# A change to a kernel

A Trainium2 kernel in raw Bass. Each change is traced through the code before it is run; then its result is given, and at the end why.

## The inputs

From the reference program:

~~~python
D_MODEL = 1024
BATCH = 1
SEQ = 512
DEPTH = 1
HEAD_DIM = 64
MIX_WIDTH = D_MODEL
FOX_WIDTH = MIX_WIDTH // 2
NSA_WIDTH = MIX_WIDTH - FOX_WIDTH
FOX_HEADS = FOX_WIDTH // HEAD_DIM
NSA_HEADS = NSA_WIDTH // HEAD_DIM
NSA_KV_HEADS = 2
NSA_GROUP = NSA_HEADS // NSA_KV_HEADS
NSA_KV_WIDTH = NSA_KV_HEADS * HEAD_DIM
Q_BLOCK = 128
CMP_BLOCK = 32
CMP_STRIDE = 16
CMP_HIDDEN = 2 * HEAD_DIM
SLC_BLOCK = 64
N_SELECT = 16
WINDOW = 512
ROPE_THETA = 10000.0
RMS_EPS = 1e-6
SLC_RATIO = SLC_BLOCK // CMP_STRIDE
CMP_PAD_LEFT = CMP_BLOCK // CMP_STRIDE - 1
N_OVERLAP = (SLC_BLOCK + CMP_BLOCK) // CMP_STRIDE - 1
IN_SPLITS = (FOX_WIDTH, FOX_WIDTH, FOX_WIDTH, FOX_HEADS, FOX_WIDTH,
             NSA_WIDTH, NSA_KV_WIDTH, NSA_KV_WIDTH, NSA_KV_WIDTH, NSA_KV_WIDTH,
             NSA_KV_WIDTH, NSA_KV_WIDTH, 3 * NSA_HEADS, NSA_WIDTH)
IN_WIDTH = 4 * FOX_WIDTH + FOX_HEADS + 2 * NSA_WIDTH + 6 * NSA_KV_WIDTH + 3 * NSA_HEADS
kernel_name = 'hybrid_fox_nsa_block'
def setup_inputs(seed: int = 0) -> dict:
    key = jax.random.key(seed)
    ks = jax.random.split(key, 16)
    f32 = jnp.float32
    def nrm(k, shape, fan_in):
        return jax.random.normal(k, shape, f32) * (fan_in ** -0.5)
    flat = CMP_BLOCK * HEAD_DIM
    return {
        'x': jax.random.normal(ks[0], (BATCH, SEQ, D_MODEL), f32),
        'c': jax.random.normal(ks[1], (BATCH, D_MODEL), f32),
        'g_pre': 1.0 + 0.05 * jax.random.normal(ks[2], (DEPTH, D_MODEL), f32),
        'g_post': 1.0 + 0.05 * jax.random.normal(ks[3], (DEPTH, D_MODEL), f32),
        'w_ada': nrm(ks[4], (DEPTH, D_MODEL, 3 * D_MODEL), D_MODEL),
        'b_ada': 0.01 * jax.random.normal(ks[5], (DEPTH, 3 * D_MODEL), f32),
        'w_in': nrm(ks[6], (DEPTH, D_MODEL, IN_WIDTH), D_MODEL),
        'b_forget': jax.random.uniform(ks[7], (DEPTH, FOX_HEADS), f32, 3.0, 6.0),
        'w_cmp_k1': nrm(ks[8], (DEPTH, flat, CMP_HIDDEN), flat),
        'w_cmp_k2': nrm(ks[9], (DEPTH, CMP_HIDDEN, HEAD_DIM), CMP_HIDDEN),
        'w_cmp_v1': nrm(ks[10], (DEPTH, flat, CMP_HIDDEN), flat),
        'w_cmp_v2': nrm(ks[11], (DEPTH, CMP_HIDDEN, HEAD_DIM), CMP_HIDDEN),
        'pe_cmp_k': 0.1 * jax.random.normal(ks[12], (DEPTH, CMP_BLOCK, HEAD_DIM), f32),
        'pe_cmp_v': 0.1 * jax.random.normal(ks[13], (DEPTH, CMP_BLOCK, HEAD_DIM), f32),
        'w_out': nrm(ks[14], (DEPTH, MIX_WIDTH, D_MODEL), MIX_WIDTH),
    }
def setup_inputs(seed=0):
    import zlib
    import numpy as np
    out = dict(_drawn_inputs(seed))
    spreads = {}
    factors = {'b_ada': 4.216, 'pe_cmp_k': 8.0, 'pe_cmp_v': 3.267}
    for name, (base, spread) in spreads.items():
        noise = np.random.default_rng([zlib.crc32(name.encode()), seed]).standard_normal(out[name].shape)
        drawn = base * np.exp(spread * noise) if base else spread * noise
        out[name] = jnp.asarray(drawn.astype(out[name].dtype))
    for name, factor in factors.items():
        out[name] = (out[name] * factor).astype(out[name].dtype)
    return out
~~~

## The kernel

This version passes the check below. Parts that the changes do not touch are left out, as marked.

~~~python
from contextlib import ExitStack
import concourse.bass as bass
from concourse import mybir
F32 = mybir.dt.float32
R32 = mybir.dt.float32r
ALU = mybir.AluOpType
ACT = mybir.ActivationFunctionType
AX_X = mybir.AxisListType.X
P = 128
SEQ = 512
DM = 1024
HD = 64
NT = SEQ // P
KD = DM // P
FOX_W = DM // 2
FOX_H = FOX_W // HD
NSA_H = FOX_H
KV_W = 2 * HD
CMP_BLOCK, CMP_STRIDE = 32, 16
NCMP = (SEQ - CMP_BLOCK) // CMP_STRIDE + 1
NC = NCMP + 1
KC = CMP_BLOCK * HD // P
EPS = 1e-6
NEG = -1.0e30
QSCALE = HD ** -0.5
C_FQ, C_FK, C_FV, C_FF = 0, FOX_W, 2 * FOX_W, 3 * FOX_W
C_FZ = C_FF + FOX_H
C_NQ = C_FZ + FOX_W
C_KC = C_NQ + FOX_W
C_VC, C_KS, C_VS, C_KW, C_VW = (C_KC + i * KV_W for i in range(1, 6))
C_NG = C_KC + 6 * KV_W
C_NZ = C_NG + 3 * NSA_H
R_C, R_GPRE, R_ADA, R_GPOST, R_PEK, R_PEV, R_END = 0, 8, 16, 40, 48, 64, 80
K_ID, K_MASK, K_CMASK, K_SEL, K_END = 0, 128, 256, 256 + NT * NC, 256 + NT * NC + 8
ORDER = [0, 1, 4, 2, 5, 3, 6, 7]
PLACE = {p: k for k, p in enumerate(ORDER)}
PROLOGUE = [("vecsT", 0)] + [("ada", n) for n in range(16)] + [("xT", d) for d in range(KD)] + [
    ("vsw", 0), ("vsw", 1), ("ffng", 0), ("kc", 0), ("ffT", 0),
    ("fv", 0), ("fv", 1), ("fv", 2), ("fv", 3), ("fq", 0), ("fk", 0)]
FILL = [
    [("fq", 1), ("fk", 1)], [("fz", 0), ("ks", 0)],
    [("nq", 0), ("vc", 0)], [("fz", 1), ("kw", 0)],
    [("hidk", 0), ("kc2", 0)], [("Sc", 0), ("hidv", 0), ("vc2", 0)], [("PcT", 0), ("nz", 0)], [("fq", 2), ("fk", 2)],
    [("nq", 1)], [("fz", 2)],
    [("Sc", 1), ("gate", 0)], [("PcT", 1), ("nz", 1)], [("fq", 3)], [("fk", 3)],
    [("nq", 2), ("gate", 1)], [("fz", 3)],
    [("Sc", 2), ("gate", 2)], [("PcT", 2), ("nz", 2)], [("nq", 3)], [("gate", 3), ("gate", 4)],
    [("Sc", 3), ("gate", 5)], [("PcT", 3), ("nz", 3)], [("gate", 6)], [("gate", 7)],
]
JOBS = PROLOGUE + [j for f in FILL for j in f]
JOB = {j: n for n, j in enumerate(JOBS)}
READERS = dict(vecsT="D", ada="D", xT="AD", vsw="AD", ffng="AD", kc="AD", ffT="D", fv="AD", fq="AD",
               fk="AD", fz="AD", vc="A", hidk="AD", hidv="AD", kc2="AD", vc2="AD", ks="AD", nq="AD",
               kw="AD", nz="AD", Sc="D", PcT="AD", gate="AD")
def emptied(who, n):
    return sum(who in READERS[k] for k, _ in JOBS[:n + 1])
NRAW, NSPLIT = 4, 4
def units_of(job):
    kind, i = job
    if kind == "vsw":
        return [("vs", 0), ("vw", 0)] if i == 0 else []
    if kind == "fv":
        return [("fv", i), ("fv", i + 1)] if i in (0, 2) else []
    if kind in ("hidk", "hidv"):
        return [(kind, 0), (kind, 1)]
    if kind in ("ada", "ffng", "kc", "fq", "fk", "fz", "vc", "ks", "nq", "kw", "nz", "gate"):
        return [job]
    return []
UNITS = [u for j in JOBS for u in units_of(j)] + [("wo", k) for k in range(KD)]
UNIT = {u: n for n, u in enumerate(UNITS)}
DIRECT = ("ada", "hidk", "hidv")
PREP = [u for u in UNITS if u[0] not in DIRECT]
SPLIT = [u for u in PREP if u[0] != "gate"]
SPLITN = {u: n for n, u in enumerate(SPLIT)}
TWO = ("ffng", "nq", "nz")
def dmas_of(u):
    return 2 if u[0] in TWO or (u[0] == "wo" and ORDER[u[1]] >= KD // 2) else 1
def landed(n):
    return 16 * sum(dmas_of(UNITS[m]) for m in range(n % NRAW, n + 1, NRAW))
JOB_OF = {u: JOB[j] for j in JOBS for u in units_of(j)}
JOB_OF["fv", 0], JOB_OF["fv", 1] = JOB["fv", 1], JOB["fv", 1]
JOB_OF["fv", 2], JOB_OF["fv", 3] = JOB["fv", 3], JOB["fv", 3]
JOB_OF["vs", 0], JOB_OF["vw", 0] = JOB["vsw", 1], JOB["vsw", 1]
ROPED = [j for j in JOBS if j[0] in ("kc", "ks", "kw", "nq")]
ROPEN = {j: n for n, j in enumerate(ROPED)}
def rope_at(job):
    return SPLIT[SPLITN[job] + (1 if job == ("nq", 3) else 2)]
MIDJOB = [("hidk", 0), ("hidv", 0)]
def prep_after():
    out, nxt, gate = {}, 0, 0
    for n, j in enumerate(JOBS):
        out[j] = []
        if j[0] == "xT" and j[1] % 2 == 0 or n < JOB["xT", 0]:
            continue
        while ("gate", gate) in JOB and n >= JOB["gate", gate] - 2:
            if any(PREP.index(rope_at(r)) < PREP.index(("gate", gate)) and JOB[r] > n for r in ROPED):
                break
            if gate >= 2 and JOB["gate", gate - 2] > n:
                break
            out[j].append(("gate", gate))
            gate += 1
        while nxt < len(SPLIT):
            u = SPLIT[nxt]
            if j[0] == "xT" and SPLITN[u] > j[1] // 2:
                break
            freed = [UNITS[r] for r in range(UNIT[u] - NRAW + 1)]
            if any(f[0] in DIRECT and JOB_OF[f] > n or f[0] == "gate" and f[1] >= gate for f in freed):
                break
            if SPLITN[u] >= NSPLIT:
                before = SPLIT[SPLITN[u] - NSPLIT]
                if before[0] == "wo" or JOB_OF[before] > n:
                    break
            out[j].append(u)
            nxt += 1
    return out, SPLIT[nxt:]
PREP_AFTER, PREP_LAST = prep_after()
INST = [(p, a, b) for p in ORDER for a in range(2) for b in ((None,) if p < 4 else (0, 1))]
NI = len(INST)
LAST_H = JOB["nz", 3]
Y_SPLIT = {22: (0, 1, 2), 23: (3, 4), 24: (5,), 25: (6, 7)}
LAST_STEP = [max(s for s, i in enumerate(INST) if i[0] == p) for p in ORDER]
QT = [(3, 0, 0, 512), (2, 1, 0, 384), (0, 1, 384, 128), (1, 2, 0, 256)]
POFF = {q: g * 512 + c for q, g, c, _ in QT}
PTG = [[(0, 0)], [(1, 0), (3, 384)], [(2, 0)]]
PTW = [512, 512, 256]
def head_of(s):
    p, a, _ = INST[s]
    return 2 * p + a
def heads_before(s):
    p, a, _ = INST[s]
    return 2 * PLACE[p] + a
def first_of_head(s):
    return INST[s][2] in (None, 0)
def last_of_head(s):
    return INST[s][2] in (None, 1)
def hybrid_layer_kernel(nc, x, c, g_pre, g_post, w_ada, b_ada, w_in, b_forget, w_cmp_k1, w_cmp_k2,
                        w_cmp_v1, w_cmp_v2, pe_cmp_k, pe_cmp_v, w_out, rope, consts, out):
    with ExitStack() as ctx:
        def sb(name, shape, dt=F32, scope=None):
            return (scope or ctx).enter_context(nc.sbuf_tensor(name, shape, dt))
        def sem(name):
            return ctx.enter_context(nc.semaphore(name))
        bank = [ctx.enter_context(nc.psum_tensor(f"bank{i}", [P, 512], F32)) for i in range(8)]
        S_BANK, PT_BANK, Y_BANK, PJ_BANK = bank[0:3], bank[3:5], bank[5], bank[6:8]
        hT_hi = sb("hT_hi", [P, KD, SEQ], R32)
        hT_lo = sb("hT_lo", [P, KD, SEQ], R32)
        raw = sb("raw", [P, NRAW, KD, P])
        w_hi = sb("w_hi", [P, NSPLIT, KD, P], R32)
        w_lo = sb("w_lo", [P, NSPLIT, KD, P], R32)
        nk_hi = sb("nk_hi", [P, 2, SEQ], R32)
        nk_lo = sb("nk_lo", [P, 2, SEQ], R32)
        cs = sb("cs", [P, 2, SEQ])
        t_sb = sb("t_sb", [P, SEQ])
        t_swap = sb("t_swap", [P, SEQ])
        t_rope = sb("t_rope", [P, SEQ])
        vn = sb("vn", [P, NT, 4, 2, HD], R32)
        prob = sb("prob", [P, 2, 1280])
        pt_hi = sb("pt_hi", [P, 3, 512], R32)
        pt_lo = sb("pt_lo", [P, 3, 512], R32)
        sz = sb("sz", [P, 2, SEQ])
        kon = sb("kon", [P, K_END])
# ... lines 162 to 198 left out
        ctx.enter_context(nc.sbuf_tensor("hold", [P, NT, DM], F32))
        with ExitStack() as ffs:
            fz = sb("ff_z", [8, SEQ], F32, ffs)
            fe = sb("ff_e", [8, SEQ], F32, ffs)
            fc = sb("ff_c", [8, SEQ], F32, ffs)
# ... lines 204 to 207 left out
        with ExitStack() as cmp:
            U = sb("U", [P, 2, SEQ], F32, cmp)
            B = sb("B", [P, KC, 2, NCMP], F32, cmp)
        gsum = sb("gsum", [P, 2, P])
        raw_landed = [sem(f"raw_landed{i}") for i in range(NRAW)]
        raw_used, hi_done, split_done, wo_used = (sem(n) for n in ("raw_used", "hi_done", "split_done", "wo_used"))
        gate_prod, gate_sum = sem("gate_prod"), sem("gate_sum")
# ... lines 215 to 237 left out
        def _(sp):
            w_in_k = w_in.rearrange("(k p) n -> p k n", p=P)
            w_ada_k = w_ada.rearrange("(k p) n -> p k n", p=P)
            first_col = dict(vs=C_VS, vw=C_VW, kc=C_KC, vc=C_VC, ks=C_KS, kw=C_KW)
            tile_col = dict(fv=C_FV, fq=C_FQ, fk=C_FK, fz=C_FZ)
            def pieces(kind, i, dst):
                if kind == "ada":
                    return [(dst, w_ada_k[:, :, i * P:(i + 1) * P])]
                if kind == "gate":
                    return [(dst, w_ada_k[:, :, 2 * DM + i * P:2 * DM + (i + 1) * P])]
                if kind in ("hidk", "hidv"):
                    w1 = (w_cmp_k1 if kind == "hidk" else w_cmp_v1).rearrange("(k p) n -> p k n", p=P)
                    return [(dst, w1[:, 8 * i:8 * i + 8, :])]
                if kind == "ffng":
                    return [(dst[:, :, 0:8], w_in_k[:, :, C_FF:C_FF + 8]),
                            (dst[:, :, 8:32], w_in_k[:, :, C_NG:C_NG + 24])]
                if kind in ("nq", "nz"):
                    c0 = (C_NQ if kind == "nq" else C_NZ) + i * HD
                    return [(dst[:, :, 0:HD], w_in_k[:, :, c0:c0 + HD]),
                            (dst[:, :, HD:P], w_in_k[:, :, c0 + 4 * HD:c0 + 5 * HD])]
# ... lines 258 to 272 left out
            sp.dma_start(kon[:, :], consts).then_inc(kon_in, 16)
            for n, (kind, i) in enumerate(UNITS):
                if n >= NRAW:
                    before = UNITS[n - NRAW]
                    if before in MIDJOB:
                        sp.wait_ge(raw_used, MIDJOB.index(before) + 1)
                    elif before[0] in DIRECT:
                        sp.wait_ge(pj_ready, JOB_OF[before] + 1)
                    elif before[0] == "gate":
                        sp.wait_ge(gate_sum, before[1] + 1)
                    else:
                        sp.wait_ge(split_done, SPLITN[before] + 1)
                for dst, src in pieces(kind, i, raw[:, n % NRAW, :, :]):
                    sp.dma_start(dst, src).then_inc(raw_landed[n % NRAW], 16)
            sp.wait_ge(s_ready, 3 * NI)
            for m in range(NT):
# ... lines 289 to 294 left out
        def _(pool):
            own = [0]
            def link(ins):
                own[0] += 1
                ins.then_inc(pool_own, 1)
                pool.wait_ge(pool_own, own[0])
# ... lines 301 to 308 left out
            pool.wait_ge(var_done, 1)
            pool.tensor_tensor(rstd[:, 0:NT], ssq[:, 0:NT], mhalf[:, 0:NT], ALU.pow).then_inc(rstd_done, 1)
            def prepare(u):
                src = raw[:, UNIT[u] % NRAW, :, :]
                if u[0] == "gate":
                    pool.wait_ge(raw_landed[UNIT[u] % NRAW], landed(UNIT[u]))
                    pool.tensor_tensor(src, src, silc[:, 0, :].unsqueeze(2).to_broadcast([P, KD, P]), ALU.mult)\
                        .then_inc(gate_prod, 1)
                    return
                n = SPLITN[u]
                w = 32 if u[0] == "ffng" else P
                pool.wait_ge(hi_done, n + 1)
                pool.tensor_tensor(w_lo[:, n % NSPLIT, :, 0:w], src[:, :, 0:w],
                                   w_hi[:, n % NSPLIT, :, 0:w].bitcast(F32), ALU.subtract).then_inc(split_done, 1)
            def rope_rest(job):
                n = ROPEN[job]
                kind, i = job
                pool.wait_ge(t_swapped, 64 * (n + 1))
                pool.wait_ge(pj_dve, emptied("D", JOB[job]))
                link(pool.tensor_tensor(t_swap[:, :], t_swap[:, :], cs[:, 1, :], ALU.mult))
                if kind == "kc":
                    pool.tensor_tensor(t_rope[:, :], t_rope[:, :], t_swap[:, :], ALU.add).then_inc(rope_done, 1)
                    return
                link(pool.tensor_tensor(t_rope[:, :], t_rope[:, :], t_swap[:, :], ALU.add))
                if kind == "nq":
                    k = PLACE[4 + i]
                    pool.wait_ge(s_ready, 3 * (LAST_STEP[k - 2] + 1))
                    hi, lo = qk_hi[:, k % 2, 0, :], qk_lo[:, k % 2, 0, :]
                else:
                    b = 0 if kind == "ks" else 1
                    hi, lo = nk_hi[:, b, :], nk_lo[:, b, :]
                link(pool.tensor_copy(hi, t_rope[:, :]))
                pool.tensor_tensor(lo, t_rope[:, :], hi.bitcast(F32), ALU.subtract).then_inc(rope_done, 1)
            def blocks(which):
                row = R_PEK if which == 0 else R_PEV
                pool.wait_ge(u_moved, 64 * (which + 1))
                if which:
                    pool.wait_ge(pj_ready, JOB["hidk", 0] + 1)
                for g in range(2):
                    src = bass.AP(tensor=U, offset=g * SEQ,
                                  ap=[[2 * SEQ, P], [2, KC], [CMP_STRIDE, NCMP]])
                    pe = vecsT[:, row:row + KC].unsqueeze(2).to_broadcast([P, KC, NCMP])
                    pool.tensor_tensor(B[:, :, g, :], src, pe, ALU.add).then_inc(b_done, 1)
            pool.wait_ge(rope_in, 16)
            pool.wait_ge(pj_dve, 1)
            for u in PREP:
                prepare(u)
                for job in ROPED:
                    if u == rope_at(job):
                        rope_rest(job)
                if u == ("kw", 0):
                    blocks(0)
                if u == ("nz", 0):
                    blocks(1)
            for m in range(NT):
                pool.wait_ge(ovar_done, m + 1)
                pool.tensor_tensor(rstd[:, m:m + 1], ssq[:, 2 * m:2 * m + 1], mhalf[:, 0:1], ALU.pow)\
                    .then_inc(orstd_done, 1)
        @block.scalar
        def _(act):
            for m in range(NT):
                act.dma_start(x_sb[:, m, :], x[m * P:(m + 1) * P, :]).then_inc(x_in[m], 16)
            act.dma_start(cs[:, :, :], rope).then_inc(rope_in, 16)
            act.dma_start(bf[:, :], b_forget.rearrange("o h -> h o")).then_inc(small_in, 16)
            act.dma_start(w2k[:, 0, :], w_cmp_k2).then_inc(small_in, 16)
            act.dma_start(w2k[:, 1, :], w_cmp_k2).then_inc(small_in, 16)
            act.dma_start(w2v[:, :], w_cmp_v2).then_inc(small_in, 16)
            act.wait_ge(pj_dve, 1)
            act.activation(silc[:, 1, :], vecsT[:, R_C:R_C + KD], ACT.Tanh, scale=0.5).then_inc(tanhc_done, 1)
            for m in range(NT):
                act.wait_ge(x_in[m], 16)
                if m:
                    act.wait_ge(sq_done, m)
                act.activation(prob[:, 0, 0:DM], x_sb[:, m, :], ACT.Square,
                               accum_out=ssq[:, m:m + 1]).then_inc(sq_done, 1)
            def move_u(which, src):
                for g in range(2):
                    rows = src[g * HD:(g + 1) * HD, :]
                    act.dma_start(U[0:HD, g, :], rows).then_inc(u_moved, 16)
                    act.dma_start(U[HD:P, g, 0:SEQ - 1], rows[:, 1:SEQ]).then_inc(u_moved, 16)
            t_jobs = [j for j in JOBS if j[0] in ("kc", "ks", "kw", "nq", "vc")]
            def evac(job):
                n = JOB[job]
                kind, i = job
                src = PJ_BANK[n % 2]
                if "A" not in READERS[kind]:
                    return
                act.wait_ge(pj_ready, n + 1)
                if kind == "xT":
                    act.wait_ge(mod_done, 1)
                    act.activation(hT_hi[:, i, :], src[:, :], ACT.Identity, bias=mod[:, i:i + 1],
                                   scale=amul[:, i:i + 1]).then_inc(pj_act, 1)
                elif kind == "vsw":
                    act.activation(vn[:, 2 * i:2 * i + 2, :, 0, :], src[:, :].rearrange("p (m h d) -> p m h d", m=2, h=4),
                                   ACT.Copy).then_inc(pj_act, 1)
                elif kind == "fv":
                    half, m2 = i // 2, i % 2
                    act.activation(vf[:, 2 * m2:2 * m2 + 2, 4 * half:4 * half + 4, 0, :],
                                   src[:, :].rearrange("p (m h d) -> p m h d", m=2, h=4), ACT.Copy).then_inc(pj_act, 1)
                elif kind in ("fq", "fk"):
                    k = PLACE[i]
                    if k >= 2:
                        act.wait_ge(s_ready, 3 * (LAST_STEP[k - 2] + 1))
                    w = 0 if kind == "fq" else 1
                    act.activation(qk_hi[:, k % 2, w, :], src[:, :], ACT.Copy,
                                   scale=QSCALE if w == 0 else 1.0).then_inc(pj_act, 1)
                elif kind == "ffng":
                    act.activation(gates[:, :, :], src[:, 0:NT * 32].rearrange("p (m n) -> p m n", m=NT)[:, :, 8:32],
                                   ACT.Tanh, scale=0.5).then_inc(pj_act, 1)
                elif kind in ("kc", "ks", "kw", "nq", "vc"):
                    k = t_jobs.index(job)
                    before = t_jobs[:k]
                    if before:
                        act.wait_ge(t_swapped, 64 * sum(j[0] != "vc" for j in before))
                        if ("vc", 0) in before:
                            act.wait_ge(u_moved, 128)
                    act.activation(t_sb[:, :], src[:, :], ACT.Copy,
                                   scale=QSCALE if kind == "nq" else 1.0)\
                       .then_inc(pj_act, 1)
                    act.wait_ge(pj_act, emptied("A", n))
                    if kind == "vc":
                        act.wait_ge(b_done, 2)
                        move_u(1, t_sb)
                    else:
                        r = ROPEN[job]
                        if r:
                            act.wait_ge(rope_done, r)
                        for q in range(4):
                            act.dma_start(t_swap[32 * q:32 * q + 32, :],
                                          t_sb[32 * (q ^ 1):32 * (q ^ 1) + 32, :]).then_inc(t_swapped, 16)
                elif kind in ("fz", "nz"):
                    k = PLACE[i if kind == "fz" else 4 + i]
                    if k >= 2:
                        act.wait_ge(y_final, 2 * (k - 1))
                    act.activation(sz[:, k % 2, :], src[:, :], ACT.Tanh, scale=0.5).then_inc(pj_act, 1)
                elif kind in ("hidk", "hidv"):
                    act.wait_ge(fills_done, 7)
                    if kind == "hidv":
                        act.wait_ge(pj_ready, JOB["kc2", 0] + 1)
                    act.activation(hid[:, :, 0:NCMP], src[:, 0:2 * NCMP].rearrange("p (g n) -> p g n", g=2),
                                   ACT.Tanh, scale=0.5).then_inc(pj_act, 1)
# ... lines 450 to 456 left out
                elif kind == "PcT":
                    if i:
                        act.wait_ge(y_ready, 2 * i)
                    act.activation(pcT[:, 0, :], src[0:2 * NC, :], ACT.Copy).then_inc(pj_act, 1)
                elif kind == "gate":
                    act.activation(gg[:, i * P:(i + 1) * P], src[:, P:2 * P], ACT.Copy).then_inc(pj_act, 1)
            def after(job):
                kind, i = job
                if kind == "kc":
                    act.wait_ge(rope_done, 1)
# ... lines 467 to 481 left out
            def exps(s):
                for k, (q, g, col, n) in enumerate(QT):
                    if col == 0:
                        act.wait_ge(max_done, 3 * s + g + 1)
                    if k == 0 and s >= 2:
                        act.wait_ge(pt_ready, 3 * (s - 2) + 3)
                    if k == 0 and s >= 2:
                        act.wait_ge(p_ready, s - 1)
                    last = act.activation(prob[:, s % 2, POFF[q]:POFF[q] + n], S_BANK[g][:, col:col + n], ACT.Exp,
# ... lines 491 to 494 left out
            def pt_copy(s, j):
                n = 3 * s + j
                act.wait_ge(pt_ready, n + 1)
                if n >= 3:
                    act.wait_ge(pv_done, n - 2)
                act.activation(pt_hi[:, j, 0:PTW[j]], PT_BANK[n % 2][:, 0:PTW[j]], ACT.Copy).then_inc(pt_hi_done, 1)
            def y_bottom(s):
                _, a, b = INST[s]
                h = head_of(s)
                if b is None:
                    act.wait_ge(pv_done, 3 * s + 3)
                else:
                    act.wait_ge(y_ready, h - FOX_H + 1)
                act.activation(ybot[HD * a:HD * a + HD, :], Y_BANK[HD:P, :], ACT.Copy).then_inc(ybot_done, 1)
            def y_high(k):
                t = ORDER[k]
                act.wait_ge(pj_ready, LAST_H + 1)
                act.wait_ge(y_final, 2 * k + 2)
                act.activation(hT_hi[:, t, :], y32[:, t, :], ACT.Copy).then_inc(yh_done, 1)
            for s in range(NI + 2):
# ... lines 515 to 517 left out
                if s < NI:
                    exps(s)
                if s >= 2 and last_of_head(s - 2):
                    y_bottom(s - 2)
                for j in FILL[s] if s < NI else []:
# ... lines 523 to 525 left out
                if s == 0:
                    after(("kc", 0))
                for k in Y_SPLIT.get(s, ()):
                    y_high(k)
                if 1 <= s <= NI:
# ... lines 531 to 538 left out
        def _(dve):
            own = [0]
            def link(ins):
                own[0] += 1
                ins.then_inc(dve_own, 1)
                dve.wait_ge(dve_own, own[0])
# ... lines 545 to 547 left out
            dve.tensor_copy(sel_r[:, :], kon[:, K_SEL:K_SEL + 8]).then_inc(consts_done, 1)
            def evac(job):
                n = JOB[job]
                kind, i = job
                src = PJ_BANK[n % 2]
                if "D" not in READERS[kind]:
                    return
                dve.wait_ge(pj_ready, n + 1)
                if "A" in READERS[kind]:
                    dve.wait_ge(pj_act, emptied("A", n))
                def low(dst, hi, frm, scale=1.0):
                    dve.scalar_tensor_tensor(dst, frm, scale, hi.bitcast(F32), ALU.mult, ALU.subtract)\
                       .then_inc(pj_dve, 1)
                if kind == "vecsT":
# ... lines 562 to 564 left out
                    link(dve.scalar_tensor_tensor(silc[:, 0, :], silc[:, 1, :], 1.0, vecsT[:, R_C:R_C + KD],
                                                  ALU.add, ALU.mult))
                    dve.tensor_scalar(silc[:, 0, :], silc[:, 0, :], 0.5, None, ALU.mult).then_inc(silc_done, 1)
                    dve.wait_ge(sq_done, NT)
                    dve.tensor_scalar(ssq[:, 0:NT], ssq[:, 0:NT], 1.0 / DM, EPS, ALU.mult, ALU.add).then_inc(var_done, 1)
                    dve.wait_ge(rstd_done, 1)
                    for m in range(NT):
                        dve.tensor_scalar(x_sb[:, m, :], x_sb[:, m, :], rstd[:, m:m + 1], None, ALU.mult)\
                           .then_inc(xn_done, 1)
                elif kind == "ada":
# ... lines 575 to 587 left out
                    dve.wait_ge(mod_done, 1)
                elif kind == "xT":
                    link(dve.tensor_scalar(t_rope[:, :], src[:, :], amul[:, i:i + 1], mod[:, i:i + 1],
                                           ALU.mult, ALU.add))
# ... lines 592 to 598 left out
                elif kind == "fv":
                    half, m2 = i // 2, i % 2
                    v = vf[:, 2 * m2:2 * m2 + 2, 4 * half:4 * half + 4, :, :]
                    dve.tensor_tensor(v[:, :, :, 1, :], src[:, :].rearrange("p (m h d) -> p m h d", m=2, h=4),
                                      v[:, :, :, 0, :].bitcast(F32), ALU.subtract).then_inc(pj_dve, 1)
                elif kind in ("fq", "fk"):
                    w = 0 if kind == "fq" else 1
                    k = PLACE[i]
                    low(qk_lo[:, k % 2, w, :], qk_hi[:, k % 2, w, :], src[:, :], QSCALE if w == 0 else 1.0)
                elif kind == "ffng":
                    dve.tensor_copy(ffc[:, :, :], src[:, 0:NT * 32].rearrange("p (m n) -> p m n", m=NT)[:, :, 0:8])\
                       .then_inc(pj_dve, 1)
                    dve.tensor_scalar(gates[:, :, :], gates[:, :, :], 1.0, 0.5, ALU.add, ALU.mult).then_inc(gates_done, 1)
                elif kind in ("kc", "ks", "kw", "nq"):
                    r = ROPEN[job]
                    dve.wait_ge(rope_in, 16)
                    if r:
                        dve.wait_ge(rope_done, r)
                    if r == 1:
                        dve.wait_ge(u_moved, 64)
                    dve.scalar_tensor_tensor(t_rope[:, :], src[:, :], QSCALE if kind == "nq" else 1.0, cs[:, 0, :],
                                             ALU.mult, ALU.mult).then_inc(pj_dve, 1)
                elif kind == "ffT":
                    dve.wait_ge(small_in, 64)
                    dve.wait_ge(fills_done, 7)
                    dve.tensor_scalar(fz[:, :], src[0:8, :], bf[:, 0:1], None, ALU.add).then_inc(pj_dve, 1)
                    dve.wait_ge(pj_dve, emptied("D", n))
                    dve.scalar_tensor_tensor(fe[:, :], fz[:, :], -1.0, fz[:, :], ALU.mult, ALU.max).then_inc(ff_abs, 1)
                    dve.wait_ge(ff_ln, 1)
                    link(dve.scalar_tensor_tensor(fz[:, :], fz[:, :], 0.0, fe[:, :], ALU.min, ALU.subtract))
                    dve.tensor_tensor_scan(fc[:, :], fo[:, :], fz[:, :], 0.0, ALU.mult, ALU.add).then_inc(ff_cum, 1)
                    dve.wait_ge(ff_hi, 1)
                    dve.scalar_tensor_tensor(cum_r[32:40, :], fc[:, :], -1.0, cum_r[0:8, :].bitcast(F32),
                                             ALU.mult, ALU.subtract).then_inc(ff_lo, 1)
                elif kind in ("fz", "nz"):
                    k = PLACE[i if kind == "fz" else 4 + i]
                    dve.scalar_tensor_tensor(sz[:, k % 2, :], sz[:, k % 2, :], 1.0, src[:, :], ALU.add, ALU.mult)\
                       .then_inc(pj_dve, 1)
                elif kind in ("hidk", "hidv"):
                    dve.scalar_tensor_tensor(hid[:, :, 0:NCMP], hid[:, :, 0:NCMP], 1.0,
                                             src[:, 0:2 * NCMP].rearrange("p (g n) -> p g n", g=2),
# ... lines 640 to 650 left out
                elif kind == "Sc":
                    compressed(i, src)
                elif kind == "gate":
                    dve.tensor_tensor(gg[:, i * P:(i + 1) * P], src[:, 0:P], gg[:, i * P:(i + 1) * P], ALU.mult)\
                       .then_inc(pj_dve, 1)
            def compressed(i, src):
# ... lines 657 to 659 left out
                if i:
                    dve.wait_ge(pj_ready, JOB["PcT", i - 1] + 1)
                last = [dve.tensor_tensor(pc[:, :, a, :], s3[:, :, a, :], cmask, ALU.add) for a in range(2)][-1]
                last.then_inc(pj_dve, 1)
                dve.wait_ge(pj_dve, emptied("D", JOB["Sc", i]))
                link(dve.tensor_reduce(rows, pc[:, :, :, :], AX_X, ALU.max))
                link(dve.tensor_scalar(rows, rows, NEG / 10, None, ALU.max))
                flat = pc[:, :, :, :].rearrange("p m a n -> p (m a) n")
                dve.tensor_tensor(flat, flat, pcs[:, 0, :].unsqueeze(2).to_broadcast([P, 2 * NT, NC]),
                                  ALU.subtract).then_inc(c_shift, 1)
                dve.wait_ge(c_exp, i + 1)
                link(dve.tensor_reduce(pcs[:, 1, :].rearrange("p (m a) -> p m a", m=NT), pc[:, :, :, :], AX_X, ALU.add))
                link(dve.tensor_scalar(pcs[:, 1, :], pcs[:, 1, :], 1e-30, None, ALU.max))
                link(dve.reciprocal(pcs[:, 2, :], pcs[:, 1, :]))
                g = bass.AP(tensor=gates, offset=3 * i, ap=[[NT * 24, P], [24, NT], [12, 2]])
                r = pcs[:, 2, :].rearrange("p (m a) -> p m a", m=NT)
                link(dve.tensor_tensor(r, r, g, ALU.mult))
                dve.tensor_tensor(flat, flat, pcs[:, 2, :].unsqueeze(2).to_broadcast([P, 2 * NT, NC]),
                                  ALU.mult).then_inc(c_prob, 1)
            def prepare(u):
                slot = UNIT[u] % NRAW
                if u[0] == "gate":
                    dve.wait_ge(gate_prod, u[1] + 1)
                    if u[1] >= 2:
                        dve.wait_ge(pj_ready, JOB["gate", u[1] - 2] + 1)
                    dve.tensor_reduce(gsum[:, u[1] % 2, :], raw[:, slot, :, :].rearrange("p k n -> p n k"), AX_X, ALU.add)\
                       .then_inc(gate_sum, 1)
                    return
                n = SPLITN[u]
                w = 32 if u[0] == "ffng" else P
                dve.wait_ge(raw_landed[slot], landed(UNIT[u]))
                if n >= NSPLIT:
                    before = SPLIT[n - NSPLIT]
                    if before[0] == "wo":
                        dve.wait_ge(wo_used, before[1] + 1)
                    else:
                        dve.wait_ge(pj_ready, JOB_OF[before] + 1)
                dve.tensor_copy(w_hi[:, n % NSPLIT, :, 0:w], raw[:, slot, :, 0:w]).then_inc(hi_done, 1)
            for j in PROLOGUE:
                evac(j)
                for u in PREP_AFTER[j]:
                    prepare(u)
            def maxima(s):
                if s >= 2:
                    dve.wait_ge(exp_done, 3 * (s - 1))
                for k, (q, g, col, n) in enumerate(QT):
                    if col == 0:
                        dve.wait_ge(s_ready, 3 * s + g + 1)
                    last = dve.tensor_reduce(negm[:, s % 2, q:q + 1], S_BANK[g][:, col:col + n], AX_X, ALU.max,
                                             negate=True)
                    if k != 1:
                        last.then_inc(max_done, 1)
            def y_out(s):
                p, a, _ = INST[s]
                h = heads_before(s)
                r = slice(HD * a, HD * a + HD)
                dve.wait_ge(ybot_done, h + 1)
                dve.tensor_tensor(y32[r, p, :], Y_BANK[0:HD, :], ybot[r, :], ALU.add).then_inc(y_done, 1)
                dve.wait_ge(y_done, h + 1)
                dve.scalar_tensor_tensor(y32[r, p, :], y32[r, p, :], 0.5, sz[r, PLACE[p] % 2, :], ALU.mult, ALU.mult)\
                   .then_inc(y_final, 1)
            def pt_low(s, j):
                n = 3 * s + j
                dve.wait_ge(pt_hi_done, n + 1)
                dve.tensor_tensor(pt_lo[:, j, 0:PTW[j]], PT_BANK[n % 2][:, 0:PTW[j]],
                                  pt_hi[:, j, 0:PTW[j]].bitcast(F32), ALU.subtract).then_inc(pt_lo_done, 1)
            def normalise(s):
# ... lines 727 to 729 left out
                link(dve.reciprocal(r, psum_row[:, s % 2, :]))
                if b is not None:
                    col = 3 * (p - 4 + 4 * a) + 1 + b
                    g = bass.AP(tensor=gates, offset=col, ap=[[NT * 24, P], [24, NT]])
                    link(dve.tensor_tensor(r, r, g, ALU.mult))
                for q, _, _, n in QT:
                    last = dve.tensor_scalar(prob[:, s % 2, POFF[q]:POFF[q] + n], prob[:, s % 2, POFF[q]:POFF[q] + n],
                                             rinv[:, s % 2, q:q + 1], None, ALU.mult)
                last.then_inc(p_ready, 1)
            def y_low(k):
                t = ORDER[k]
                dve.wait_ge(yh_done, k + 1)
                dve.tensor_tensor(hT_lo[:, t, :], y32[:, t, :], hT_hi[:, t, :].bitcast(F32), ALU.subtract)\
                   .then_inc(yl_done, 1)
            dve.wait_ge(gates_done, 1)
            for s in range(NI + 2):
# ... lines 746 to 748 left out
                if s < NI:
                    maxima(s)
                if s >= 2 and last_of_head(s - 2):
                    y_out(s - 2)
                if s < NI:
                    normalise(s)
                for j in FILL[s] if s < NI else []:
                    evac(j)
                    for u in PREP_AFTER[j]:
                        prepare(u)
                for k in Y_SPLIT.get(s, ()):
                    y_low(k)
                if 1 <= s <= NI:
                    pt_low(s - 1, 2)
            for u in PREP_LAST:
                prepare(u)
            for m in range(NT):
                for half in range(2):
# ... lines 767 to 784 left out
        def _(pe):
            def mm3(dst, l_hi, l_lo, r_hi, r_lo, start, stop):
                pe.matmul(dst, l_hi, r_hi, start=start, stop=False)
                pe.matmul(dst, l_hi, r_lo, start=False, stop=False)
                return pe.matmul(dst, l_lo, r_hi, start=False, stop=stop)
            def wait_raw(u):
                pe.wait_ge(raw_landed[UNIT[u] % NRAW], landed(UNIT[u]))
                return UNIT[u] % NRAW
            def wait_split(u):
                pe.wait_ge(split_done, SPLITN[u] + 1)
                return SPLITN[u] % NSPLIT
            def job(j):
                n = JOB[j]
                kind, i = j
                dst = PJ_BANK[n % 2]
# ... lines 800 to 809 left out
                elif kind == "ada":
# ... lines 811 to 815 left out
                    last.then_inc(pj_ready, 1)
                elif kind == "xT":
                    pe.wait_ge(xn_done, NT)
                    for m in range(NT):
                        last = pe.transpose(dst[:, m * P:(m + 1) * P], x_sb[:, m, i * P:(i + 1) * P], ident)
                    last.then_inc(pj_ready, 1)
                elif kind in ("vsw", "fv"):
                    if kind == "vsw":
                        wait_split(("vs", 0))
                        slot = wait_split(("vw", 0)) - 1
                        m2 = i
                        pe.wait_ge(pj_dve, emptied("D", JOB["xT", KD - 1]))
                    else:
                        half, m2 = i // 2, i % 2
# ... lines 830 to 845 left out
                elif kind == "ffT":
                    pe.wait_ge(pj_dve, emptied("D", JOB["ffng", 0]))
                    for m in range(NT):
                        last = pe.transpose(dst[0:8, m * P:(m + 1) * P], ffc[:, m, :], ident)
                    last.then_inc(pj_ready, 1)
                elif kind in ("kc", "fq", "fk", "fz", "vc", "ks", "nq", "kw", "nz"):
                    slot = wait_split(j)
                    for k in range(KD):
                        last = mm3(dst[:, :], w_hi[:, slot, k, :], w_lo[:, slot, k, :], hT_hi[:, k, :], hT_lo[:, k, :],
                                   k == 0, k == KD - 1)
                    last.then_inc(pj_ready, 1)
                elif kind in ("hidk", "hidv"):
                    pe.wait_ge(b_done, 2 if kind == "hidk" else 4)
                    for kk in range(KC):
                        if kk % 8 == 0:
# ... lines 861 to 867 left out
                elif kind in ("kc2", "vc2"):
                    pe.wait_ge(small_in, 64)
                    pe.wait_ge(pj_dve, emptied("D", JOB["hidk" if kind == "kc2" else "hidv", 0]))
                    h2 = hid[:, :, :].rearrange("p g n -> p (g n)")
                    if kind == "kc2":
# ... lines 873 to 876 left out
                elif kind == "Sc":
                    pe.wait_ge(rope_done, ROPEN["nq", i] + 1)
                    pe.wait_ge(pj_dve, emptied("D", JOB["kc2", 0]))
                    for m in range(NT):
                        tok = slice(m * P, (m + 1) * P)
# ... lines 882 to 885 left out
                elif kind == "PcT":
# ... lines 887 to 890 left out
                    last.then_inc(pj_ready, 1)
                elif kind == "gate":
                    pe.wait_ge(gate_sum, i + 1)
                    pe.wait_ge(fills_done, 7)
# ... lines 895 to 901 left out
            def scores(s):
                p, a, b = INST[s]
                r = slice(HD * a, HD * a + HD)
                slot = PLACE[p] % 2
                if b is None:
                    pe.wait_ge(pj_dve, emptied("D", JOB["fk", p]))
                    k_hi, k_lo = qk_hi[r, slot, 1, :], qk_lo[r, slot, 1, :]
                else:
                    pe.wait_ge(rope_done, 1 + max(ROPEN["nq", p - 4], ROPEN["ks" if b == 0 else "kw", 0]))
                    k_hi, k_lo = nk_hi[r, b, :], nk_lo[r, b, :]
                if s == 0:
                    pe.wait_ge(consts_done, 3)
                    pe.wait_ge(ff_lo, 1)
                for k, (q, g, col, n) in enumerate(QT):
                    if col == 0 and s >= 1:
                        pe.wait_ge(exp_done, 3 * (s - 1) + g + 1)
                    dst = S_BANK[g]
                    tok = slice(q * P, (q + 1) * P)
                    mm3(dst[:, col:col + n], qk_hi[r, slot, 0, tok], qk_lo[r, slot, 0, tok], k_hi[:, 0:n], k_lo[:, 0:n],
                        True, False)
                    if b is None:
                        h = head_of(s)
                        pe.matmul(dst[:, col:col + n], sel_r[:, h:h + 1].to_broadcast([P, P]), cum_r[:, 0:n],
# ... lines 925 to 928 left out
            def transposes(s, j):
                n = 3 * s + j
                if j == 0:
                    pe.wait_ge(p_ready, s + 1)
                if n >= 2:
                    pe.wait_ge(pt_lo_done, n - 1)
                for kt, col in PTG[j]:
                    for q in range(kt, NT):
                        o = POFF[q] + kt * P
                        last = pe.transpose(PT_BANK[n % 2][:, col + (q - kt) * P:col + (q - kt + 1) * P],
                                            prob[:, s % 2, o:o + P], ident)
                last.then_inc(pt_ready, 1)
            def values(s, j):
                p, a, b = INST[s]
                h = head_of(s)
                pe.wait_ge(pt_lo_done, 3 * s + j + 1)
                if first_of_head(s) and j == 0 and s:
                    pe.wait_ge(y_done, heads_before(s))
                for kt, col in PTG[j]:
# ... lines 948 to 955 left out
                if b is not None and last_of_head(s) and j == 2:
                    g = slice(NC * a, NC * a + NC)
                    pe.wait_ge(pj_dve, emptied("D", JOB["PcT", p - 4]))
                    v = vcb[g, :, :].rearrange("p s d -> p (s d)")
                    pe.matmul(Y_BANK[:, :], v, pcT[g, 0, :], start=False, stop=False)
# ... lines 961 to 977 left out
            def project(kt, m):
                slot = SPLITN["wo", kt] % NSPLIT
                tok = slice(m * P, (m + 1) * P)
                pair = ORDER[kt]
                for half in range(2):
                    w = slice(4 * half, 4 * half + 4)
                    last = mm3(bank[2 * m + half][:, :], hT_hi[:, pair, tok], hT_lo[:, pair, tok],
                               w_hi[:, slot, w, :], w_lo[:, slot, w, :], kt == 0, kt == KD - 1)
                    if kt == KD - 1:
                        last.then_inc(o_ready, 1)
                return last
            for kt in range(KD // 2):
                wait_split(("wo", kt))
                pe.wait_ge(yl_done, kt + 1)
                if kt == 0:
                    pe.wait_ge(exp_done, 3 * NI)
                    pe.wait_ge(pt_lo_done, 3 * NI)
                    pe.wait_ge(y_done, FOX_H + NSA_H)
                    pe.wait_ge(pj_act, emptied("A", len(JOBS) - 1))
                    pe.wait_ge(pj_dve, emptied("D", len(JOBS) - 1))
                for m in range(NT):
                    last = project(kt, m)
# ... lines 1000 to 1006 left out
_INS = ["x", "c", "g_pre", "g_post", "w_ada", "b_ada", "w_in", "b_forget", "w_cmp_k1", "w_cmp_k2",
        "w_cmp_v1", "w_cmp_v2", "pe_cmp_k", "pe_cmp_v", "w_out"]
_STACKED = ("w_ada", "w_in", "w_cmp_k1", "w_cmp_k2", "w_cmp_v1", "w_cmp_v2", "pe_cmp_k", "pe_cmp_v", "w_out")
def _rope_tables():
    import numpy as np
    inv = (1.0 / (np.float32(10000.0) ** (np.arange(0, HD, 2, dtype=np.float32) / np.float32(HD)))).astype(np.float32)
    ang = np.arange(SEQ, dtype=np.float32)[:, None] * inv[None, :]
    cos, sin = np.cos(ang).T, np.sin(ang).T
    return np.ascontiguousarray(np.stack([np.tile(cos, (4, 1)), np.concatenate([-sin, sin, -sin, sin])], 1).astype(np.float32))
# ... lines 1016 to 1028 left out
def kernel(**inputs):
# ... lines 1030 to 1040 left out
    for name, a in given.items():
        arrays[f"in_{name}_dram"] = a
        args.append(nc.dram_tensor(f"in_{name}_dram", a.shape, _mybir.dt.from_np(a.dtype), kind="ExternalInput").ap())
    args.append(nc.dram_tensor("out_0_dram", (SEQ, DM), _mybir.dt.float32, kind="ExternalOutput").ap())
# ... lines 1045 to 1048 left out
~~~

## The check

Each version is built for the chip and then run in the instruction-level simulator with its race detector on. The run must end, and the outputs must be finite and agree with the reference within bounds. A version can fail by a data race, a semaphore race, a deadlock, NaN or inf, wrong values, a read of memory that it has not written, or a refusal by the build. The simulator fills memory that was never written with NaN and refuses most reads of bytes that still belong to an earlier tile.

## Change 1, to the kernel above

~~~diff
--- before.py
+++ after.py
@@ -38,8 +38,8 @@
     ("vsw", 0), ("vsw", 1), ("ffng", 0), ("kc", 0), ("ffT", 0),
     ("fv", 0), ("fv", 1), ("fv", 2), ("fv", 3), ("fq", 0), ("fk", 0)]
 FILL = [
-    [("fq", 1), ("fk", 1)], [("fz", 0), ("ks", 0)],
-    [("nq", 0), ("vc", 0)], [("fz", 1), ("kw", 0)],
+    [("fq", 1), ("fk", 1)], [("ks", 0), ("fz", 0)],
+    [("nq", 0), ("vc", 0)], [("kw", 0), ("fz", 1)],
     [("hidk", 0), ("kc2", 0)], [("Sc", 0), ("hidv", 0), ("vc2", 0)], [("PcT", 0), ("nz", 0)], [("fq", 2), ("fk", 2)],
     [("nq", 1)], [("fz", 2)],
     [("Sc", 1), ("gate", 0)], [("PcT", 1), ("nz", 1)], [("fq", 3)], [("fk", 3)],
@@ -83,37 +83,47 @@
 JOB_OF["vs", 0], JOB_OF["vw", 0] = JOB["vsw", 1], JOB["vsw", 1]
 ROPED = [j for j in JOBS if j[0] in ("kc", "ks", "kw", "nq")]
 ROPEN = {j: n for n, j in enumerate(ROPED)}
-def rope_at(job):
-    return SPLIT[SPLITN[job] + (1 if job == ("nq", 3) else 2)]
 MIDJOB = [("hidk", 0), ("hidv", 0)]
-def prep_after():
-    out, nxt, gate = {}, 0, 0
+def plan():
+    vector, gpsimd = {}, {}
+    nxt, prod, gate = 0, 0, 0
+    prod_at = []
+    free_at = {}
     for n, j in enumerate(JOBS):
-        out[j] = []
+        vector[j], gpsimd[j] = [], []
+        for u in UNITS:
+            if u[0] in DIRECT and JOB_OF[u] == n:
+                free_at[u] = n
+        if j in ROPED:
+            gpsimd[j].append(("rope", j))
         if j[0] == "xT" and j[1] % 2 == 0 or n < JOB["xT", 0]:
             continue
-        while ("gate", gate) in JOB and n >= JOB["gate", gate] - 2:
-            if any(PREP.index(rope_at(r)) < PREP.index(("gate", gate)) and JOB[r] > n for r in ROPED):
-                break
-            if gate >= 2 and JOB["gate", gate - 2] > n:
-                break
-            out[j].append(("gate", gate))
+        def refilled(u):
+            return all(free_at.get(b, len(JOBS)) + RELOAD <= n for b in UNITS[:max(UNIT[u] - NRAW + 1, 0)])
+        while gate < prod and prod_at[gate] < n and (gate < 2 or JOB["gate", gate - 2] <= n):
+            vector[j].append(("gate", gate))
+            free_at["gate", gate] = n
             gate += 1
-        while nxt < len(SPLIT):
-            u = SPLIT[nxt]
-            if j[0] == "xT" and SPLITN[u] > j[1] // 2:
-                break
-            freed = [UNITS[r] for r in range(UNIT[u] - NRAW + 1)]
-            if any(f[0] in DIRECT and JOB_OF[f] > n or f[0] == "gate" and f[1] >= gate for f in freed):
-                break
+        for _ in range(3):
+            if ("gate", prod) in JOB and refilled(("gate", prod)):
+                gpsimd[j].append(("gate", prod))
+                prod_at.append(n)
+                prod += 1
+            u = SPLIT[nxt] if nxt < len(SPLIT) else None
+            if u is None or j[0] == "xT" and SPLITN[u] > j[1] // 2 or not refilled(u):
+                continue
             if SPLITN[u] >= NSPLIT:
                 before = SPLIT[SPLITN[u] - NSPLIT]
                 if before[0] == "wo" or JOB_OF[before] > n:
-                    break
-            out[j].append(u)
+                    continue
+            vector[j].append(u)
+            gpsimd[j].append(u)
+            free_at[u] = n
             nxt += 1
-    return out, SPLIT[nxt:]
-PREP_AFTER, PREP_LAST = prep_after()
+    return vector, gpsimd, SPLIT[nxt:]
+RELOAD = 1
+PREP_AFTER, POOL_AFTER, PREP_LAST = plan()
+assert all(JOB_OF[u] > n for n, j in enumerate(JOBS) for u in PREP_AFTER[j] if u in JOB_OF)
 INST = [(p, a, b) for p in ORDER for a in range(2) for b in ((None,) if p < 4 else (0, 1))]
 NI = len(INST)
 LAST_H = JOB["nz", 3]
@@ -351,15 +361,18 @@
                     pool.tensor_tensor(B[:, :, g, :], src, pe, ALU.add).then_inc(b_done, 1)
             pool.wait_ge(rope_in, 16)
             pool.wait_ge(pj_dve, 1)
-            for u in PREP:
+            for j in JOBS:
+                for u in POOL_AFTER[j]:
+                    if u[0] == "rope":
+                        rope_rest(u[1])
+                    else:
+                        prepare(u)
+                if j == ("fk", 1):
+                    blocks(0)
+                if j == ("hidk", 0):
+                    blocks(1)
+            for u in PREP_LAST:
                 prepare(u)
-                for job in ROPED:
-                    if u == rope_at(job):
-                        rope_rest(job)
-                if u == ("kw", 0):
-                    blocks(0)
-                if u == ("nz", 0):
-                    blocks(1)
             for m in range(NT):
                 pool.wait_ge(ovar_done, m + 1)
                 pool.tensor_tensor(rstd[:, m:m + 1], ssq[:, 2 * m:2 * m + 1], mhalf[:, 0:1], ALU.pow)\
~~~

### Trace

1. Hunks in order.
   - `FILL` swaps ks with fz0 and kw with fz1. This changes job numbers, unit numbers and the `PJ_BANK` parity of those jobs.
   - `rope_at` and `prep_after` go and `plan()` comes. It builds `PREP_AFTER` (vector engine), `POOL_AFTER` (gpsimd) and `PREP_LAST`, which sets the order of `raw`, `w_hi`, `w_lo` and `gsum` work. `RELOAD = 1` and an assert are added.
   - The gpsimd main loop now walks `JOBS`. Rope runs at its own job, `blocks(0)` after fk1, `blocks(1)` after hidk, and `PREP_LAST` at the end.

2. Numbers. Jobs: ada 1–16, xT 17–24, vsw 25–26, ffng 27, kc 28, ffT 29, fv 30–33, fq0 34, fk0 35, fq1 36, fk1 37, ks 38, fz0 39, nq0 40, vc 41, kw 42, fz1 43, hidk 44, kc2 45, Sc0 46, hidv 47, vc2 48, PcT0 49, nz0 50, fq2 51, fk2 52, nq1 53, fz2 54, Sc1 55, gate0 56, up to gate7 76. Units: vs 16, kc 19, fq0 24, ks 28, fz0 29, nq0 30, vc 31, kw 32, fz1 33, hidk 34–35, hidv 36–37, nz0 38, fq2 39, fk2 40, nq1 41, fz2 42, gate0 43, nz3 56, gate7 58, wo0 59.

3. Does the plan place every unit in time, or does the assert fire? Run by hand (job at which each is prepared): vs 18, vw 20, ffng 22, kc 24, fv0 and fv1 26 (`before` is vs/vw, job 26), fv2 27, fv3 28, fq0 and fk0 31, fq1 and fk1 33, ks 34, fz0 35, nq0 36, vc 37, kw 38, fz1 39. Then nz0 needs unit 34 free (44+1), giving 45, with fq2 also 45. fk2 and nq1 need hidv (47+1): 48. Next fz2 50, nz1 51, fq3 52, fk3 53, nq2 54, fz3 58, nz2 59, nq3 60, nz3 61, wo0 and wo1 70, wo2 71, wo3 74. wo4 stops at `before[0] == "wo"` and starts `PREP_LAST`. Each number is below its unit's job (tightest: fq0 31 against 34, fv 26–28 against 31 and 33, kc 24 against 28), so the assert holds for splits.

4. Gates. Products on gpsimd: gate0 48 (units up to 39 free), gate1 52, gate2 54, gate3 and gate4 59, gate5 60, gate6 63, gate7 66. Vector sums: 49, 53, 56 (needs `JOB["gate", 0]` = 56), 62, 65, 69, 70, 72. Their jobs are 56, 62, 65, 69, 70, 72, 75, 76. All eight are placed, each strictly early, so no gate job waits for a sum that is never issued.

5. Can the vector engine, gpsimd and SP lock on `raw`? A preparation of unit u at job n waits for a load that SP issues after `UNITS[UNIT[u] - NRAW]` is freed. `refilled` demands all units up to UNIT−4 freed at job ≤ n−1, and SP goes in unit order, so the prefix test covers every earlier load too. Example, gate4 at 59: unit 54 needs unit 50 (gate2, summed at 56), and 51–53 need 47–49, freed by 58. Beside loads and the vector engine's preparations, the gpsimd items of earlier jobs depend on evacuations of earlier jobs and, for the nq ropes, on earlier scores, plus the two `blocks` calls taken next.

6. `blocks(0)` after fk1: `pool.wait_ge(u_moved, 64)`. The transfers come from `after(("kc", 0))`, run when `s == 0` after the evacuations of fq1 and fk1. That waits `rope_done` 1, from gpsimd at job 28, earlier on the same queue. The rest of `after` is left out. Vector ks waits `u_moved` 64 for r = 1, and the activation engine's vc waits `b_done` 2; both lie after job 37. No cycle.

7. `blocks(1)` after hidk: waits `u_moved` 128 (vc, job 41, released by `blocks(0)`) and `pj_ready` 45. PE hidk needs units 34 and 35, whose slots are freed by nq0 (36) and vc (37). scores(4) and scores(5) need nq0's and kw's ropes, queued at 40 and 42, ahead of this wait. hidv waits `b_done` 4 at job 47. Closed.

8. Rope at its own job: the operand split is earlier, so PE can reach the job. The wait `s_ready, 3 * (LAST_STEP[k - 2] + 1)` for nq0..nq3 names steps 1, 7, 13, 15, while the jobs sit in fills 2, 8, 14, 18. Each step's scores precede that fill's consumers. The activation engine's `rope_done, r` and the vector engine's `rope_done, r`, with the vector engine's `u_moved` 64 for r = 1 and gpsimd's waits on `t_swapped` and `pj_dve`, keep `t_swap` and `t_rope` single-owner. Order kc, ks, nq0, kw in `ROPED` is unchanged by the swaps, and the scores threshold follows `ROPEN`.

9. Moved reads over reused space. `gsum` is allocated after `cmp` closes, so its 1024 bytes may lie on `U` (4096 bytes). Could the vector engine write `gsum` while `blocks(1)` still reads `U`? The first write is gate0 at job 49, behind `gate_prod` 1, and gpsimd issues that product at job 48, after `blocks(1)` at 44. The Trainium skill's GPSIMD page warns that consecutive Pool instructions do not hold its cores to each other, but an instruction completes only when all eight cores are done with it, so the waited `gate_prod` covers `blocks(1)`. Besides, in between gpsimd also splits nz0 and fq2 at 45, and PE hidv waits `b_done` 4, which all of `blocks(1)` must complete. SP issues unit 43 after them, and the gate0 product waits `raw_landed` for unit 43. That is a semaphore chain.

10. Suppose `B` lay on the ff scratch. The reads of `fc` end in ffT's evacuation (`ff_lo`, job 29). Before `blocks(0)` gpsimd has waited `hi_done` for fq0 (31) through vc (37), vector instructions behind that one in strict FIFO. Before writing `U`, `after` waits `rope_done` 1; the rest of it is left out and not changed.

11. Split slots: `JOB_OF[before] <= n` with `dve.wait_ge(pj_ready, JOB_OF[before] + 1)`, then `hi_done`, guards `w_hi` and `w_lo`. For fz1 the predecessor by four is now fz0 (job 39), prepared at 39. The hi, split, product and sum counters rise in the order both queues share. `gsum[:, u % 2]` keeps its wait on gate u−2. `silc` was written before any of the `hi_done` waits that precede the first product.

12. `PJ_BANK` and evacuation: the counts come from `emptied` over the new `JOBS`, and every engine takes jobs from the same list. `t_jobs` still has kc, ks, nq0, vc, kw, so kw waits 64·3 on `t_swapped` and `u_moved` 128. Any job-specific wait in the omitted parts of `job` cannot be read.

13. Weighing: no fault was met. The riskiest new access is the gate0 product and sum, pulled ahead to jobs 48 and 49 near `U`'s last reads; `pe.wait_ge(b_done, 2 if kind == "hidk" else 4)` with SP's refill order closes it. The arithmetic is unchanged, so values should hold. The forecast is a pass, with the remaining doubt in omitted lines.

Verdict before the run: it passes the check (chance of passing: 85 in 100).

### Result

The version passed the check.

## Why change 1 passed

A near version deadlocked:

~~~text
DeadlockException: Deadlock detected!
simulate(): machine quiescent with 16 timeline(s) still parked — deadlock:
  Core 0: DVE waits for SP, SP waits for DVE.
  Core 0: DVE is stuck at I-1928 (EventSemaphore, just before kernel.py:709): raw_landed0 (Sem100) is 256 and must be >= 288. SP I-176 (DMACopy, kernel.py:295) would add 16, but comes 2 instructions after I-172, where SP is stuck; 3 more instructions would add to it.
  Core 0: SP is stuck at I-172 (DMACopy, kernel.py:295): gate_sum (Sem109) is 2 and must be >= 3. DVE I-1960 (TensorReduce, kernel.py:697) would add 1, but comes 20 instructions after I-1928, where DVE is stuck; 5 more instructions would add to it.
[cut]
~~~

From that version to this one:

~~~diff
--- before.py
+++ after.py
@@ -88,4 +88,5 @@
     vector, gpsimd = {}, {}
     nxt, prod, gate = 0, 0, 0
+    prod_at = []
     free_at = {}
     for n, j in enumerate(JOBS):
@@ -99,7 +100,6 @@
             continue
         def refilled(u):
-            m = UNIT[u] - NRAW
-            return m < 0 or free_at.get(UNITS[m], len(JOBS)) + RELOAD <= n
-        while ("gate", gate) in JOB and gate < prod and n >= JOB["gate", gate] - 2:
+            return all(free_at.get(b, len(JOBS)) + RELOAD <= n for b in UNITS[:max(UNIT[u] - NRAW + 1, 0)])
+        while gate < prod and prod_at[gate] < n and (gate < 2 or JOB["gate", gate - 2] <= n):
             vector[j].append(("gate", gate))
             free_at["gate", gate] = n
@@ -108,4 +108,5 @@
             if ("gate", prod) in JOB and refilled(("gate", prod)):
                 gpsimd[j].append(("gate", prod))
+                prod_at.append(n)
                 prod += 1
             u = SPLIT[nxt] if nxt < len(SPLIT) else None
~~~

The place most likely to break is the shared `raw` ring. SP fills the slots in unit order, so one unit still unfreed holds back the load four units later and every load after it, whatever slot that load uses. The rule comes from the code: SP's loop over `UNITS` with a wait before each load.

The near version's `refilled` tested only `UNITS[m]`, and it held a gate sum until `n >= JOB["gate", gate] - 2`. Recounted, nz3 is unit 56 and gate4 is unit 54. With those lines nz3 is split at job 62, once nq3 (unit 52) is freed at 61. The gate2 sum comes only at 63. The message agrees: SP at I-172 waits `gate_sum` 3, so gate4's load is waiting for gate2's sum. DVE at I-1928 waits `raw_landed0` 288, which equals `landed(56)`. The sum at I-1960 sits behind that wait.

Here `all(... for b in UNITS[:max(UNIT[u] - NRAW + 1, 0)])` requires every unit that SP must pass first to be freed at an earlier job. Gate sums now go as soon as `prod_at[gate] < n` and the `gsum` test allow. So gate2 is summed at 56, nz3 is split at 61, and all units up to 52 are free by then. Whether the prefix test alone would do was not run.

The trace in hindsight. The forecast was right. Step 5 decided it: it states that SP goes in unit order and that the prefix test covers every earlier load, which is the test whose absence, together with the late gate sums, deadlocked the near version. Steps 3 and 4 supply the schedule, and their preparation, product and sum jobs recount as printed. Only step 3's list of the tightest splits is wrong: fq1 (33 against 36) is as tight as fq0, and fv is looser than several splits that the list leaves out; the assert holds all the same. Step 13 ranks the `gsum` reuse as riskiest. The near run points instead to the refill order of step 5, though step 9's chain for `gsum` also recounts. Steps 6, 10 and 12 rested partly on left-out lines of `after` and `job`. In the simulator the pass settles those doubts for this version; it settles nothing about the chip.

To carry over. When consumers of a ring of buffers filled by one in-order queue are rescheduled, check that the previous owner of the same slot and every unit before that owner in the fill order are freed before the consumer's wait, and not only that owner.
